# Attention output projection: order of the Strassen products, sums that form the weights, and operand tiles held in SBUF instead of being copied to DRAM

A Trainium2 kernel in Tile, reviewed for correctness before it was run.

## The reference

~~~python
import jax, jax.numpy as jnp
from jax import lax
import numpy as np
D_MODEL = 1024
BATCH = 1
SEQ = 1024
DEPTH = 2
N_MIXERS = 2
HEAD_DIM = 64
N_Q_HEADS = D_MODEL // HEAD_DIM
N_KV_HEADS = N_Q_HEADS // 4
GROUP = N_Q_HEADS // N_KV_HEADS
Q_DIM = N_Q_HEADS * HEAD_DIM
KV_DIM = N_KV_HEADS * HEAD_DIM
QKV_DIM = Q_DIM + 2 * KV_DIM
WINDOW = 128
BLOCK = 128
ROT_DIM = HEAD_DIM // 4
ROPE_THETA = 500000.0
NEG_INF = -1e30
HGRN_DK = 128
HGRN_HEADS = D_MODEL // HGRN_DK
HGRN_DV = D_MODEL // HGRN_HEADS
CHUNK = 64
D_FF = 4 * D_MODEL
NORM_EPS = 1e-5
N_ATTN_LAYERS = (DEPTH + N_MIXERS - 1) // N_MIXERS
N_HGRN_LAYERS = DEPTH // N_MIXERS
kernel_name = "hybrid_swa_sink_hgrn2_sqrelu"
def rmsnorm(x, gain):
    xf = x.astype(jnp.float32)
    y = xf * lax.rsqrt(jnp.mean(jnp.square(xf), axis=-1, keepdims=True) + NORM_EPS)
    return (y * gain.astype(jnp.float32)).astype(x.dtype)
def rotary_tables(positions):
    inv_freq = ROPE_THETA ** (-jnp.arange(0, ROT_DIM, 2, dtype=jnp.float32) / ROT_DIM)
    ang = positions.astype(jnp.float32)[..., None] * inv_freq
    return jnp.cos(ang), jnp.sin(ang)
def apply_partial_rotary(x, cos, sin):
    half = ROT_DIM // 2
    cos = cos.astype(x.dtype)
    sin = sin.astype(x.dtype)
    x1 = x[..., :half]
    x2 = x[..., half:ROT_DIM]
    return jnp.concatenate([x1 * cos - x2 * sin, x2 * cos + x1 * sin, x[..., ROT_DIM:]], axis=-1)
def sliding_window_attention(h, positions, w_qkv, b_qkv, sinks, w_o):
    bsz, seq, _ = h.shape
    nb = seq // BLOCK
    qkv = h @ w_qkv + b_qkv
    q = qkv[..., :Q_DIM].reshape(bsz, seq, N_KV_HEADS, GROUP, HEAD_DIM)
    k = qkv[..., Q_DIM:Q_DIM + KV_DIM].reshape(bsz, seq, N_KV_HEADS, HEAD_DIM)
    v = qkv[..., Q_DIM + KV_DIM:].reshape(bsz, seq, N_KV_HEADS, HEAD_DIM)
    cos, sin = rotary_tables(positions)
    q = apply_partial_rotary(q, cos[:, :, None, None, :], sin[:, :, None, None, :])
    k = apply_partial_rotary(k, cos[:, :, None, :], sin[:, :, None, :])
    qb = q.reshape(bsz, nb, BLOCK, N_KV_HEADS, GROUP, HEAD_DIM)
    def band(t):
        tp = jnp.pad(t, ((0, 0), (BLOCK, 0), (0, 0), (0, 0)))
        tp = tp.reshape(bsz, nb + 1, BLOCK, N_KV_HEADS, HEAD_DIM)
        return jnp.concatenate([tp[:, :-1], tp[:, 1:]], axis=2)
    kb = band(k)
    vb = band(v)
    scores = jnp.einsum('bnqkgd,bnskd->bnkgqs', qb, kb).astype(jnp.float32) * (HEAD_DIM ** -0.5)
    qi = jnp.arange(BLOCK)[:, None]
    kj = jnp.arange(2 * BLOCK)[None, :]
    delta = qi + BLOCK - kj
    key_pos = jnp.arange(nb)[:, None, None] * BLOCK + kj[None] - BLOCK
    mask = (delta >= 0) & (delta < WINDOW) & (key_pos >= 0)
    scores = jnp.where(mask[None, :, None, None], scores, NEG_INF)
    sink = sinks.astype(jnp.float32).reshape(1, 1, N_KV_HEADS, GROUP, 1, 1)
    m = jnp.maximum(jnp.max(scores, axis=-1, keepdims=True), sink)
    e = jnp.exp(scores - m)
    probs = e / (jnp.sum(e, axis=-1, keepdims=True) + jnp.exp(sink - m))
    out = jnp.einsum('bnkgqs,bnskd->bnqkgd', probs.astype(vb.dtype), vb)
    return out.reshape(bsz, seq, Q_DIM) @ w_o
def hgrn2_recurrence(h, lower_bound, w_in, g_norm, w_o):
    bsz, seq, _ = h.shape
    nc = seq // CHUNK
    q, f, i, g = jnp.split(h @ w_in, 4, axis=-1)
    q = jax.nn.silu(q.astype(jnp.float32))
    lb = lower_bound.astype(jnp.float32)
    forget = lb + (1.0 - lb) * jax.nn.sigmoid(f.astype(jnp.float32))
    k = 1.0 - forget
    log_f = jnp.log(forget)
    def to_chunks(t, d):
        return t.reshape(bsz, nc, CHUNK, HGRN_HEADS, d).transpose(1, 0, 3, 2, 4)
    xs = (to_chunks(q, HGRN_DK), to_chunks(k, HGRN_DK),
          to_chunks(i.astype(jnp.float32), HGRN_DV), to_chunks(log_f, HGRN_DK))
    causal = jnp.tril(jnp.ones((CHUNK, CHUNK), dtype=bool))
    def chunk_step(state, inp):
        qc, kc, vc, lc = inp
        b = jnp.cumsum(lc, axis=2)
        o_inter = jnp.einsum('bhtd,bhde->bhte', qc * jnp.exp(b), state)
        diff = b[:, :, :, None, :] - b[:, :, None, :, :]
        decay = jnp.exp(jnp.where(causal[None, None, :, :, None], diff, -jnp.inf))
        scores = jnp.einsum('bhtd,bhtsd,bhsd->bhts', qc, decay, kc)
        o_intra = jnp.einsum('bhts,bhse->bhte', scores, vc)
        b_last = b[:, :, -1]
        new_state = jnp.exp(b_last)[..., None] * state + jnp.einsum(
            'bhsd,bhse->bhde', kc * jnp.exp(b_last[:, :, None, :] - b), vc)
        return new_state, o_inter + o_intra
    state0 = jnp.zeros((bsz, HGRN_HEADS, HGRN_DK, HGRN_DV), jnp.float32)
    _, o = lax.scan(chunk_step, state0, xs)
    o = o.transpose(1, 0, 3, 2, 4).reshape(bsz, seq, HGRN_HEADS * HGRN_DV)
    o = rmsnorm(o, g_norm) * jax.nn.silu(g.astype(jnp.float32))
    return o.astype(h.dtype) @ w_o
def sqrelu_mlp(h, w_up, w_down):
    return jnp.square(jax.nn.relu(h @ w_up)) @ w_down
def setup_inputs(seed: int = 0) -> dict:
    key = jax.random.key(seed)
    ks = jax.random.split(key, 16)
    f32 = jnp.float32
    def nrm(k, shape, scale):
        return jax.random.normal(k, shape, f32) * scale
    x = jax.random.normal(ks[0], (BATCH, SEQ, D_MODEL), f32)
    positions = jnp.broadcast_to(jnp.arange(SEQ, dtype=jnp.int32)[None, :], (BATCH, SEQ))
    return {
        "x": x,
        "positions": positions,
        "mix_norm": 1.0 + nrm(ks[1], (DEPTH, D_MODEL), 0.02),
        "mlp_norm": 1.0 + nrm(ks[2], (DEPTH, D_MODEL), 0.02),
        "final_norm": 1.0 + nrm(ks[3], (D_MODEL,), 0.02),
        "attn_w_qkv": nrm(ks[4], (N_ATTN_LAYERS, D_MODEL, QKV_DIM), D_MODEL ** -0.5),
        "attn_b_qkv": nrm(ks[5], (N_ATTN_LAYERS, QKV_DIM), 0.02),
        "attn_sinks": nrm(ks[6], (N_ATTN_LAYERS, N_Q_HEADS), 0.5),
        "attn_w_o": nrm(ks[7], (N_ATTN_LAYERS, Q_DIM, D_MODEL), Q_DIM ** -0.5),
        "hgrn_w_in": nrm(ks[8], (N_HGRN_LAYERS, D_MODEL, 4 * D_MODEL), D_MODEL ** -0.5),
        "hgrn_g_norm": 1.0 + nrm(ks[9], (N_HGRN_LAYERS, HGRN_HEADS * HGRN_DV), 0.02),
        "hgrn_w_o": nrm(ks[10], (N_HGRN_LAYERS, HGRN_HEADS * HGRN_DV, D_MODEL), D_MODEL ** -0.5),
        "hgrn_lower_bounds": nrm(ks[11], (DEPTH, HGRN_HEADS * HGRN_DK), 0.1),
        "mlp_w_up": nrm(ks[12], (DEPTH, D_MODEL, D_FF), D_MODEL ** -0.5),
        "mlp_w_down": nrm(ks[13], (DEPTH, D_FF, D_MODEL), D_FF ** -0.5),
    }
def reference(x, positions, mix_norm, mlp_norm, final_norm, attn_w_qkv, attn_b_qkv, attn_sinks,
              attn_w_o, hgrn_w_in, hgrn_g_norm, hgrn_w_o, hgrn_lower_bounds, mlp_w_up, mlp_w_down):
    lbs = jnp.cumsum(jax.nn.softmax(hgrn_lower_bounds.astype(jnp.float32), axis=0), axis=0)
    lbs = lbs - lbs[0:1]
    for layer in range(DEPTH):
        j = layer // N_MIXERS
        h = rmsnorm(x, mix_norm[layer])
        if layer % N_MIXERS == 0:
            y = sliding_window_attention(h, positions, attn_w_qkv[j], attn_b_qkv[j],
                                         attn_sinks[j], attn_w_o[j])
        else:
            y = hgrn2_recurrence(h, lbs[layer], hgrn_w_in[j], hgrn_g_norm[j], hgrn_w_o[j])
        x = x + y.astype(x.dtype)
        h = rmsnorm(x, mlp_norm[layer])
        x = x + sqrelu_mlp(h, mlp_w_up[layer], mlp_w_down[layer]).astype(x.dtype)
    return rmsnorm(x, final_norm)
_drawn_inputs = setup_inputs
def setup_inputs(seed=0):
    import zlib
    import numpy as np
    out = dict(_drawn_inputs(seed))
    spreads = {}
    factors = {'mix_norm': 4.24,
     'final_norm': 8.943,
     'attn_sinks': 37.87,
     'hgrn_g_norm': 22.663,
     'hgrn_lower_bounds': 8.0,
     'mlp_norm': 5.717}
    for name, (base, spread) in spreads.items():
        noise = np.random.default_rng([zlib.crc32(name.encode()), seed]).standard_normal(out[name].shape)
        drawn = base * np.exp(spread * noise) if base else spread * noise
        out[name] = __import__('jax').numpy.asarray(drawn.astype(out[name].dtype))
    for name, factor in factors.items():
        out[name] = (out[name] * factor).astype(out[name].dtype)
    return out
~~~

## The kernel before

This version passed the check below.

Parts that the change does not touch are left out, as marked.

~~~python
import heapq
from contextlib import ExitStack
import numpy as np
import concourse.bass as bass
import concourse.tile as tile
from concourse import mybir
from concourse.masks import make_identity
F32 = mybir.dt.float32
F32R = mybir.dt.float32r
I32 = mybir.dt.int32
AF = mybir.ActivationFunctionType
ALU = mybir.AluOpType
AX = mybir.AxisListType
P = 128
T = 1024
D = 1024
KT = D // P
NH = 2
TH = T // NH
FF = 4096
MT = FF // P
EPS = 1e-5
N_PAR = 6 * KT
NHQ = 16
NG = 4
HD = 64
ROT = 16
NBLK = T // P
BPH = NBLK // NH
NEG = -1e30
INV_FREQ = [float(v) for v in np.float32(500000.0) ** (-np.arange(0, ROT, 2, dtype=np.float32) / np.float32(ROT))]
MAGIC = 12582912.0
TWO_PI = (6.28125, 2029.0 / 2**20, 2 * np.pi - 6.28125 - 2029.0 / 2**20)
PI_DOWN = float(np.float32(3.1415925))
BUFS = {"a": 60, "t": 18, "m": 6, "sm": 8, "wr": 6, "wh": 5, "wl": 5, "p": 4, "q": 4}
CH = 64
QB = 32
LEVELS = 5
NCH = 16
HOMES = "aaaaaaaaaaaa"
K_SPANS = ((-1, 3), (2, 6), (5, 8))
# ... lines 42 to 63 left out
class Buf:
# ... lines 65 to 72 left out
    def conflicts(self, part, writes):
        for k in self.keys(part):
            if k in self.writer:
                yield self.writer[k]
            if writes:
                yield from self.readers.get(k, ())
    def note(self, op, part, writes):
        if not writes:
            for k in part or (None,):
                self.readers.setdefault(k, []).append(op)
        elif part is None:
            self.writer, self.readers = {None: op}, {}
        else:
            for k in part:
                self.writer[k], self.readers[k] = op, []
    def handle(self):
        if self.tile is None:
            tag = f"{self.tag}_{self.slot}"
            self.tile = self.pool.tile(self.shape, self.dtype, tag=tag, name=self.name, bufs=1)
# ... lines 92 to 97 left out
ENGINES = ("SP", "PE", "ACT", "DVE", "Pool")
LATENCY = {
# ... lines 100 to 105 left out
WEIGH = 1.0
DRAIN = {"whole": 200.0, "columns": 200.0}
LOAD, STORE = 4200.0,3200.0
SUM = 6400.0
HALF = {"ACT": 125.0, "DVE": 105.0}
READERS = {"ACT": "DVE", "DVE": "ACT"}
TABLES = {AF.Sqrt: "sqrt", AF.Sin: "sin", AF.Exp: "exp", AF.Tanh: "exp"}
WAIT = 0.5
FIRST = {"SP": 700.0, "PE": 850.0, "ACT": 700.0, "DVE": 800.0, "Pool": 800.0}
TABLE, REUSE, PASSES = 1283.0, 200.0, 4
FULL = {512: 227.3, 256: 119.8}
LEAD = 100
BEHIND = 120
PAIR = slice(0, TH // 2), slice(TH // 2, TH)
WARM = 9
EVACUATE = 100
HK = KT // 2
INNER = 4, 4
FIRSTS = 2, 2
ORDER, AHEAD, HELD = (1, 5, 2, 6, 3, 7, 4), 2, (3, 7, 4)
class Schedule:
# ... lines 127 to 267 left out
    def backward(self, done):
# ... lines 269 to 309 left out
        for bufs in self.tags.values():
            bufs.sort(key=lambda b: min(place[op] for op in b.users))
    def order(self):
        best = None
        for k in range(PASSES):
# ... lines 315 to 324 left out
    def issue(self, lay_out):
        ops = self.order()
        lay_out()
        for op in ops:
            op.ways[op.engine][0]()
class Net:
    def __init__(self, ctx, tc, io):
# ... lines 332 to 335 left out
        self.pool = ctx.enter_context(tc.tile_pool(name="sb", bufs=1))
        self.pp = ctx.enter_context(tc.tile_pool(name="ps", bufs=1, space=bass.MemoryType.PSUM))
        self.dram = ctx.enter_context(tc.tile_pool(name="dr", bufs=1, space=bass.MemoryType.DRAM))
# ... lines 339 to 357 left out
    def tile(self, tag, bufs, shape, dt, pool=None):
        self.n += 1
        return self.s.tile(pool or self.pool, bufs, list(shape), dt, tag, f"{tag}{self.n}")
    def const(self, shape, dt=F32):
        return self.tile(f"c{self.n}", 1, shape, dt)
    def a(self, dt=F32, shape=(P, TH)):
        return self.tile("a", BUFS["a"], shape, dt)
    def t(self, dt=F32, shape=(P, TH), tag="t"):
        return self.tile(tag, BUFS[tag], shape, dt)
    def psum(self, tag="p"):
        return self.tile(tag, BUFS[tag], (P, TH), F32, self.pp)
# ... lines 369 to 374 left out
    def keep(self, v):
        d = self.tile(f"d{self.n}", 1, (P, TH), F32, self.dram)
# ... lines 377 to 432 left out
    def raw(self, src):
        r = self.tile("wr", BUFS["wr"], (P, TH), F32)
        self.dma(r, src, 4 * P * TH)
        return r
    def weight_split(self, z, first=0, engines=("ACT",), parts=False):
        hi, lo = (self.tile(tag, BUFS[tag], (P, TH), F32R) for tag in ("wh", "wl"))
# ... lines 439 to 468 left out
    def sum_squares(self, tiles, n=TH):
# ... lines 470 to 476 left out
        return acc
    def token_rstd(self, acc, inner=1.0, outer=1.0, n=TH, keep=False, more=(), busy=(0, 0)):
        ps = self.psum("q")
        nb = n // P
# ... lines 481 to 496 left out
        self.stt(z, v, -0.5 * outer, z, ALU.mult, ALU.mult, 4)
        if keep:
            y, r = self.const((P, BPH)), y
        else:
# ... lines 501 to 503 left out
    def lay_out(self):
        for v in (self.par, self.ones, self.ident, self.prev_mask, self.mean, self.eps, self.neg, *self.square[:1]):
            v.buf.handle()
        for tag in ("a", "t", "wr", "wh", "wl"):
            for k in range(BUFS[tag]):
                self.pool.tile([P, TH], F32, tag=f"{tag}_{k}", name=f"{tag}_first{k}", bufs=1)
# ... lines 510 to 533 left out
    def square_relu(self, m, hf, c, psum):
# ... lines 535 to 539 left out
        else:
# ... lines 541 to 545 left out
            self.s.add({"ACT": (on_act, 2 * (94 + TH * 0.834) + 150)}, [c], [c])
        self.hid[m, hf] = self.keep(r)
    def gained(self, which, kt, hf):
        u = self.t()
# ... lines 550 to 555 left out
    def begin(self, which):
        self.b, self.u = {k: [] for k in range(1, 8)}, []
        for kt in range(KT):
            u = self.gained(which, kt, 0)
            self.b[1 + kt // HK].append(self.split(u))
            self.u.append(self.keep(u))
            yield
    def finish(self, which, upper_first=False, keep=False):
        x, t, q01, q11 = self.b, [], [], []
        self.u3, self.u5 = [], []
# ... lines 566 to 569 left out
        def lower():
            for j in range(HK):
# ... lines 572 to 574 left out
                x[5].append(self.split(t[j]))
                if keep:
                    self.u5.append(self.keep(t[j]))
        def upper():
            for j in range(HK):
                q11.append(self.gained(which, j + HK, 1))
                x[3].append(self.split(q11[j]))
                if keep:
                    self.u3.append(self.keep(q11[j]))
        for part in (upper, lower) if upper_first else (lower, upper):
            part()
# ... lines 586 to 592 left out
        for j in range(HK):
            z = stored(j + HK)
            self.tt("any", z, z, t[j], ALU.subtract)
            x[4].append(self.split(z))
            if keep:
                self.u4.append(self.keep(z))
        return x
    def mlp_first(self, layer):
        self.layer, self.hid, self.y = layer, {}, {}
        yield from self.begin(2 + layer)
        if not layer:
            self.weigh(0)
    def mlp_second(self):
        self.first = [self.pair_first(m) for m in range(FIRSTS[self.layer])]
        x = self.finish(2 + self.layer, keep=True)
        if not self.layer:
            self.weigh(1)
        return x
    def product(self, ps, w, x, start, n=TH):
        more = {} if start else {"skip_group_check": True}
        for j in range(HK):
            c = slice(j * P, j * P + P)
            self.mm3(ps, (w[0][:, c], w[1][:, c]), x[j], start and j == 0, j == HK - 1, n, **more)
    def strassen_weights(self, first, second, done=(), inner=()):
# ... lines 617 to 622 left out
        self.tt("any", s4, a[0, 1], s2, ALU.subtract)
        order = [(1, a[0, 0]), (5, s1), (2, a[0, 1]), (6, s2), (3, s4), (7, s3), (4, a[1, 1])]
        order = [(name, z) for name, z in order if name not in done]
        own = {2: a[0, 1], 3: s4, 5: s1}
        for leaf, rows, names, places in inner:
            if rows:
                up, low = (z if isinstance(z, View) else own[z] if isinstance(z, int) else self.raw(z) for z in rows)
                upper, lower = self.t(tag="m"), self.t(tag="m")
                L, R = slice(0, 2 * P), slice(2 * P, TH)
# ... lines 632 to 636 left out
            for name, place in zip(names, places):
                order.insert(place, ((leaf, name), self.rows[leaf][name]))
        self.fourth, self.fifth = s4, s1
        w = {name: self.weight_split(z, 2 * P * (isinstance(name, tuple) and name[1] == "4")) for name, z in order}
        self.s.lead = 0
        return w
    def inner_operands(self, own, kept, homes, stream=False):
# ... lines 644 to 648 left out
        L, R = slice(0, 2 * P), slice(2 * P, TH)
# ... lines 650 to 660 left out
        if not homes:
            for name, parts in list(x.items()):
                x[name] = [self.tile(f"d{self.n}", 1, (P, TH), F32, self.dram) for _ in range(2)]
# ... lines 664 to 681 left out
    def inner_products(self, leaf, w, x, sums, steps, fresh=()):
        main, side = (self.psum()[:, : 2 * P] for _ in range(2))
        L, R = slice(0, 2 * P), slice(2 * P, TH)
# ... lines 685 to 708 left out
    def pair_first(self, m):
# ... lines 710 to 713 left out
        main, own, u1 = self.psum("q"), self.psum(), self.t()
        self.product(main, w[0], self.b[1], True)
        self.copy(u1, main)
        self.product(own, w[1], self.b[2], True)
        self.tt("DVE", u1, own, u1, ALU.add)
        self.square_relu(m, 0, u1, False)
        return main
    def pair(self, m, x, leaves):
# ... lines 722 to 726 left out
        if leaves and odd:
            inner.append((5, (self.fifth, 5), four, (5, 6, 7, 8)))
            inner.append((3, (self.fourth, 3), four if last else four[:2], (9, 12, 13, 14)))
            if last:
                inner.append((4, (up[m - 1 + half][:, TH:], up[m + half][:, TH:]), four, (12, 14, 16, 18)))
        elif leaves and m > INNER[self.layer] + 1:
            inner.append((4, (up[m - 2 + half][:, TH:], up[m - 1 + half][:, TH:]), four, (1, 3, 5, 7)))
            inner.append((3, (), four[2:], (2, 5)))
# ... lines 735 to 751 left out
        if leaves:
            if not begun:
                self.product(main, w[1], x[1], True)
                u1 = read(main)
                self.sums[2].append((m, u1))
            if odd and not begun:
                z2 = leaf(2, ((1, 2), (6, 5), (7, 3), (4,)))
                now = [[z2], [z2], [z2], [z2]]
            elif m > INNER[self.layer] + 1:
                z4, z3 = leaf(4, ((1, 2), (6, 5), (7, 3), (4,))), self.rest
                z3.send(w)
                now = [[z4, z3], [z4, z3], [z4], [z4]]
        elif not begun:
            own = self.psum()
            self.product(main, w[1], x[1], True)
            u1 = read(main)
            self.product(own, w[2], x[2], True)
            self.tt("DVE", u1, own, u1, ALU.add)
            self.square_relu(m, 0, u1, False)
        between(0)
        if not leaves:
            self.product(side, w[5], x[5], True)
            p5 = read(side)
        elif odd:
            early, p5 = (self.t() for _ in range(2))
            run(self.inner_products(5, w, self.quarters[5], [early, p5], ((1, 2), (6, 5), (7, 3), (4,)), (1, 6, 5, 4)))
# ... lines 778 to 780 left out
        between(1)
        self.product(main, w[6], x[6], False)
        u2 = read(main)
        if leaves:
# ... lines 785 to 789 left out
        else:
            self.product(side, w[3], x[3], False)
            self.tt("DVE", u2, side, u2, ALU.add)
            self.square_relu(m, 1, u2, False)
        between(2)
        if leaves and last:
            u3 = self.t()
            z4 = self.inner_products(4, w, self.quarters[4], [self.sums[4][-1][1], u3], ((1, 2), (6,), (5, 7), (3, 4)))
            next(z4)
        self.product(main, w[7], x[7], False)
        if leaves and last:
            next(z4)
# ... lines 802 to 811 left out
        if not leaves:
            self.product(main, w[4], x[4], False)
            self.square_relu(m + half, 0, main, True)
            return
        if odd and not begun:
            for n, u in self.sums[2][-2:]:
                self.square_relu(n, 0, u, False)
        elif m > INNER[self.layer] + 1:
            for n, u in self.sums[3][-3:-1]:
                self.square_relu(n, 1, u, False)
# ... lines 822 to 833 left out
    def mlp(self, cut):
        x = self.mlp_second()
        for m in range(MT // 2):
# ... lines 837 to 844 left out
            if self.layer and m == 1:
                self.weigh(0)
                self.weigh(1)
        yield from self.down(cut)
    def hidden(self, i, hf, p):
        z = self.t()
        self.dma(z, self.hid[p + i * MT // 2, hf], 4 * P * TH)
        return z
    def operands(self, name, p, T, S, held=False):
# ... lines 854 to 858 left out
        if name == 1:
            self.corner = a(0, 0), h(0, 0)
            w, x = self.corner
        elif name == 5:
            first, q00 = self.corner
            T[p] = x = sum_of(self.a(), h(0, 1), q00)
            w = self.t(tag="m")
            self.dma_sum(w, *(self.io["down"][self.layer, k, p, :, 1] for k in range(2)))
        elif name == 6:
            T[p] = x = sum_of(T[p], h(1, 1), T[p])
            w = S[p]
        elif name == 7:
            x = sum_of(self.t(), h(1, 1), h(0, 1))
            w = sum_of(self.t(tag="m"), a(0, 0), a(1, 0))
        elif name == 4:
            x = sum_of(T[p], h(1, 0), T[p])
            w = a(1, 1)
        elif name == 2:
            w, x = a(0, 1), h(1, 0)
            S[p] = sum_of(S[p], w, S[p])
# ... lines 879 to 979 left out
    def rope_tables(self):
# ... lines 981 to 1014 left out
        for z in (self.trig[0], self.trig[1], minus):
            d = self.tile(f"d{self.n}", 1, (P, n), F32, self.dram)
# ... lines 1017 to 1031 left out
    def attention_constants(self):
        self.sink = self.const((P, NHQ))
        self.dma(self.sink, self.io["sinks"].partition_broadcast(P), 4 * P * NHQ)
        W = NG * HD
# ... lines 1036 to 1048 left out
        self.dk = self.tile(f"d{self.n}", 1, (2 * NG * HD, T), F32, self.dram)
        self.dq = {(hf, gp): self.tile(f"d{self.n}", 1, (NHQ * HD, TH), F32, self.dram) for hf in range(NH) for gp in range(2)}
# ... lines 1051 to 1133 left out
    def qkv(self, hf, h, r, ahead=()):
        W = NG * HD
# ... lines 1136 to 1150 left out
                first, last = kt == 0, kt == KT - 1
                for b in range(BPH if cg == 0 else 0):
                    tok = slice(b * P, b * P + P)
                    hi = hh[:, tok].only(b // 2) if start else hh[:, tok]
                    self.mm3(vp[b // 2][:, b % 2 * W : b % 2 * W + W], (hi, hl[:, tok]), tuple(z[:, :W].only(0) if start else z[:, :W] for z in w), first and b % 2 == 0,
                             last, W, skip_group_check=True)
                sides = w if cg else [z[:, W:] for z in w]
                for m, ps in enumerate(qp if cg else kp):
                    self.mm3(ps, tuple(z[:, m * P : m * P + P] for z in sides), (hh, hl), first, last)
                yield
            if cg == 0:
                total = self.spread(r)
                for z, scale in zip(shares, (1.0, HD**-0.5)):
                    self.act(z, total, AF.Copy, scale=scale)
                self.keys(hf, kp, shares[0], self.table(hf, True))
                for b in range(BPH):
                    self.value(hf * BPH + b, vp[b // 2][:, b % 2 * W : b % 2 * W + W], r[:, b : b + 1])
                tables = self.table(hf, False)
            else:
                for m, ps in enumerate(qp):
                    self.queries(hf, cg - 1, m, ps, shares[1], tables)
    def value(self, n, ps, r):
        W = NG * HD
        if n % 2 == 0:
            self.v.append(self.a(F32, (P, 2, W)))
        v = self.v[n // 2][:, n % 2].only(n)
        self.stt(v, ps, r, self.bias_v, ALU.mult, ALU.add, W)
        if n % 2 == 0:
            self.dv.append(self.a(F32, (P, 2, W)))
        if n:
            before = self.v[(n - 1) // 2][:, (n - 1) % 2].only(n - 1)
            self.tt("any", self.dv[n // 2][:, n % 2].only(n), v, before, ALU.subtract, W)
    def attend(self, hf, out):
        blocks = range(hf * BPH, hf * BPH + BPH)
        for gp in range(NG // 2):
            stacks = [[self.a(F32R) for _ in range(4)] for _ in range(2)]
            for k, z in enumerate(sum(stacks, [])):
                self.dma(z.bitcast(F32), self.dq[hf, gp][k * P : k * P + P], 4 * P * TH, late=1000.0)
            for e in range(2):
                g = 2 * gp + e
                for j in range(2):
                    out[g, j] = self.a()
                sign = 1.0 if hf == gp else -1.0
                for n in blocks[::4]:
                    parts = []
                    for b in range(n, n + 4):
                        parts.append(self.attend_block(g, b, stacks[e]))
                        yield
                    self.values(g, n, parts, out, sign)
    def values(self, g, n, parts, out, sign):
        both = [y for block in parts for y, v in block]
        po = [self.psum("q").rearrange("p (h s) -> p h s", h=2) for _ in range(2)]
        for b, block in enumerate(parts):
            for k, (y, v) in enumerate(block):
                for rr in range(2):
                    self.mm(po[b // 2][rr * HD : rr * HD + HD, :, b % 2 * P : b % 2 * P + P], v, y[:, 2 * rr : 2 * rr + 2],
                            k == 0, k == len(block) - 1, 2 * P, 2.0, "columns", both)
        for b in range(2):
            for j in range(2):
                self.act(out[g, j][:, b * 2 * P : b * 2 * P + 2 * P].only(n + 2 * b), po[b][:, j], AF.Copy, 2 * P, scale=sign)
    def attend_block(self, g, n, stacks):
        i = (n >= 3) + (n >= 6)
        c = slice((n - 1 - K_SPANS[i][0]) * P, (n + 1 - K_SPANS[i][0]) * P)
        tok = slice((n % BPH) * P, (n % BPH) * P + P)
        ks, kl = self.ks[i][g].only(*((m, k) for m in (n - 1, n) for k in (0, HD))), self.kl[i][g].only(n - 1, n, "o")
        m = self.t(F32, (P, 4, P + 2), "m")
        self.ts("Pool", m[:, :, P : P + 1], self.sink[:, 4 * g : 4 * g + 4].unsqueeze(2), 1.0, None, ALU.mult, None, 4)
        scores = [self.psum("q").rearrange("p (h s) -> p h s", h=2) for _ in range(2)]
        for h in range(4):
            self.mm(scores[h // 2][:, h % 2], stacks[h][:, tok], ks[:, c], h % 2 == 0, False, 2 * P)
        for h in range(4):
            self.mm(scores[h // 2][:, h % 2], stacks[h][:, tok], kl[:, c], False, h % 2 == 1, 2 * P)
        for jj, ps in enumerate(scores):
            mj = m[:, 2 * jj : 2 * jj + 2, :P].only(jj)
            self.copy(mj, ps[:, :, P:], 2 * P)
            prev = ps[:, :, :P] if n else self.neg.unsqueeze(2).to_broadcast([P, 2, P])
            mask = self.prev_mask.unsqueeze(1).to_broadcast([P, 2, P])
            self.op("DVE", self.nc.vector.copy_predicated, [mj], [mask, prev], 70 + 2 * P * 1.04, mj, mask, prev)
        mx, den = self.t(F32, (P, 4), "sm"), self.t(F32, (P, 4), "sm")
        self.op("DVE", self.nc.vector.tensor_reduce, [mx], [m], 610, mx, m[:, :, : P + 1], AX.X, ALU.max, negate=True)
        for j in range(4):
            mj = m[:, j, : P + 1].only(f"e{j}")
            self.act(mj, mj, AF.Exp, P, bias=mx[:, j : j + 1], accum=den[:, j : j + 1].only(j))
        self.op("DVE", self.nc.vector.reciprocal, [den], [den], 100, den, den)
        self.tt("any", m[:, :, :P], m[:, :, :P], den.unsqueeze(2).to_broadcast([P, 4, P]), ALU.mult)
        pt = self.psum("q").rearrange("p (h s) -> p h s", h=4)
        for j in range(4):
            self.transpose(pt[:, j], m[:, j, :P])
        own, v = self.t(F32, (P, 4, P)), self.v[n // 2].only(n)[:, n % 2, g * HD : g * HD + HD]
        mask = self.own_t.unsqueeze(1).to_broadcast([P, 4, P])
        if n:
            y = self.t(F32, (P, 4, P))
            self.copy(y, pt)
            self.tt("any", own, y, mask, ALU.mult)
            parts = [(y, self.v[(n - 1) // 2].only(n - 1)[:, (n - 1) % 2, g * HD : g * HD + HD]),
                     (own, self.dv[n // 2].only(n)[:, n % 2, g * HD : g * HD + HD])]
        else:
            self.tt("DVE", own, pt, mask, ALU.mult)
            parts = [(own, v)]
        return parts
    def proj_weight(self, name, p, kept):
        a = lambda i, k: self.io["wo"][k, p, :, i]
        self.s.lead = LEAD
        if name in (1, 2, 4):
            z = self.raw(a(*{1: (0, 0), 2: (0, 1), 4: (1, 1)}[name]))
        elif name == 7:
            z = self.t(tag="m")
            self.dma_sum(z, a(0, 0), a(1, 0))
        else:
            if name == 5:
                z = kept[p] = self.a()
                self.dma_sum(z, a(1, 0), a(1, 1))
            else:
                z = kept[p]
                self.dma_add(z, a(0, 0) if name == 6 else a(0, 1))
        w = self.weight_split(z)
        self.s.lead = 0
        return w
    def o_proj(self, out, b):
        kept, ready, p1, p5, later, x = {}, {}, [], [], [], {k: [] for k in range(1, 8)}
        order = [(name, p) for name in (1, 2, 5, 6, 3, 7, 4) for p in range(HK)]
        main = [self.psum() for _ in range(HK)]
        b00, n10 = b
        for p in range(HK):
            x[1].append(self.split(b00[p]))
            b00[p] = self.keep(b00[p])
        for p in range(HK):
            x[2].append(self.split(n10[p], sign=-1.0))
            n10[p] = self.keep(n10[p])
        def product(name, bank, start, stop=True):
            more = {} if start else {"skip_group_check": True}
            todo = order.index((name, 0))
            for p in range(HK):
                for q in order[: todo + p + 1 + 1]:
                    if q not in ready:
                        ready[q] = self.proj_weight(*q, kept)
                w = ready[name, p]
                for m in range(HK):
                    c = slice(m * P, m * P + P)
                    self.mm3(bank[m], (w[0][:, c], w[1][:, c]), x[name][p], start and p == 0, p == HK - 1, **more)
                yield
        def residual(m, hf):
            z = self.a()
            self.dma(z, self.io["x"][hf, m], 4 * P * TH)
            return z
        yield from product(1, main, True)
        for m in range(HK):
            z = self.a()
            self.copy(z, main[m])
            p1.append(z)
        yield from product(2, main, False)
        for m in range(HK):
            z = self.x[m][0] = residual(m, 0)
            self.tt("DVE", z, main[m], z, ALU.add)
            self.copy(main[m], p1[m], psum=False)
        n01, n10k = [out[1][0 + p // 2, p % 2] for p in range(HK)], n10
        t, n01k = n01, [self.keep(z) for z in n01]
        for p in range(HK):
            self.dma_add(t[p], b00[p])
            x[5].append(self.split(t[p]))
        yield from product(5, main, False)
        for m in range(HK):
            z = p1[m]
            self.tt("DVE", z, main[m], z, ALU.subtract)
            p5.append(z)
        yield
        b11 = [out[1][2 + p // 2, p % 2] for p in range(HK)]
        for p in range(HK):
            self.dma_add(t[p], b11[p])
            x[6].append(self.split(t[p], sign=-1.0))
            x[3].append(self.split(b11[p]))
        for p in range(HK):
            self.dma_add(t[p], n10k[p])
            x[4].append(self.split(t[p]))
            self.dma_add(b11[p], n01k[p])
            x[7].append(self.split(b11[p]))
        yield from product(6, main, False)
        for m in range(HK):
            z = self.a()
            self.copy(z, main[m])
            self.dma_add(z, self.io["x"][1, m])
            later.append(z)
        side = [self.psum("q") for _ in range(HK)]
        yield from product(3, side, True)
        for m in range(HK):
            self.x[m][1] = later[m]
            self.tt("DVE", later[m], side[m], later[m], ALU.add)
        later = []
        yield from product(7, main, False)
        for m in range(HK):
            z = self.a()
            self.tt("DVE", z, p5[m], main[m], ALU.subtract)
            self.dma_add(z, self.io["x"][0, m + HK])
            later.append(z)
        for m in range(HK):
            z = self.x[m + HK][1] = residual(m + HK, 1)
            self.tt("DVE", z, z, main[m], ALU.subtract)
        yield from product(4, side, True)
        for m in range(HK):
            z = self.x[m + HK][0] = later[m]
            self.tt("DVE", z, z, side[m], ALU.subtract)
        yield
    def attention(self, layer):
        self.v, self.dv, self.ks, self.kl = [], [], [None] * 3, [None] * 3
        out = [{}, {}]
        ahead = self.first_loads()
        h = [self.scaled(layer, 0)]
        self.attention_constants()
        run(self.qkv(0, *h[0], ahead))
        self.load_x([1])
        h.append(self.scaled(layer, 1))
        interleave(self.attend(0, out[0]), self.qkv(1, *h[1]), 16, 24)
        tiles = [[out[0][2 * k + p // 2, p % 2] for p in range(HK)] for k in range(2)]
        proj, first = self.o_proj(out, tiles), self.mlp_first(layer)
        for k, _ in enumerate(self.attend(1, out[1])):
            if k % 4 < 3 or k == 15:
                next(proj)
        for k in range(14):
            next(proj)
            if k % 3 == 2:
                next(first)
        run(proj)
        run(first)
    def hgrn_constants(self):
        bounds = self.const((P, 2 * KT))
        self.dma(bounds, self.io["lb"], 4 * P * 2 * KT)
        l0, l1 = (bounds[:, i * KT : i * KT + KT] for i in range(2))
        top, e0, e1, lb = (self.const((P, KT)) for _ in range(4))
        self.tt("DVE", top, l0, l1, ALU.max, KT)
        for e, l in ((e0, l0), (e1, l1)):
            self.tt("DVE", e, l, top, ALU.subtract, KT)
            self.act(e, e, AF.Exp, KT)
        self.tt("DVE", lb, e0, e1, ALU.add, KT)
        self.op("DVE", self.nc.vector.reciprocal, [lb], [lb], 100, lb, lb)
        self.tt("DVE", e0, e0, lb, ALU.mult, KT)
        self.tt("DVE", e1, e1, lb, ALU.mult, KT)
        self.tt("DVE", lb, e0, e1, ALU.add, KT)
        self.tt("DVE", lb, lb, e0, ALU.subtract, KT)
        self.f_mul, self.f_add = self.const((P, KT)), self.const((P, KT))
        self.ts("DVE", self.f_mul, lb, -0.5, 0.5, ALU.mult, ALU.add, KT)
        self.tt("DVE", self.f_add, self.f_mul, lb, ALU.add, KT)
        nc = self.nc
        si, ti, bits = (self.t(I32, (P, QB)) for _ in range(3))
        self.op("Pool", nc.gpsimd.iota, [si], [], 300, si, pattern=[[0, QB]], base=0, channel_multiplier=1)
        self.op("Pool", nc.gpsimd.iota, [ti], [], 300, ti, pattern=[[1, QB]], base=0, channel_multiplier=0)
        self.ts("DVE", si, si, QB - 1, None, ALU.bitwise_and, None, QB)
        self.tt("DVE", bits, si, ti, ALU.bitwise_xor, QB)
        self.diag = self.const((P, QB))
        self.ts("DVE", self.diag, bits, 0, None, ALU.is_equal, None, QB)
        self.level_mask = []
        for lg in range(LEVELS):
            mask, later = self.const((P, QB), I32), self.t(I32, (P, QB))
            self.ts("DVE", mask, bits, lg, None, ALU.logical_shift_right, None, QB)
            self.ts("DVE", mask, mask, 1, None, ALU.is_equal, None, QB)
            self.ts("DVE", later, ti, 1 << lg, None, ALU.bitwise_and, None, QB)
            self.ts("DVE", later, later, 0, None, ALU.is_gt, None, QB)
            self.tt("DVE", mask, mask, later, ALU.mult, QB)
            self.level_mask.append(mask)
    def put_by(self, views):
        return [self.keep(v.bitcast(F32)) for v in views]
    def take_back(self, kept):
        views = [self.a(F32R) for _ in kept]
        for v, k in zip(views, kept):
            self.dma(v.bitcast(F32), k, 4 * P * TH)
        return views
    def fetched(self, operands):
        return [self.take_back(z) if isinstance(z, list) else z for z in operands]
    def two_first(self, which, e, x):
        self.s.lead = LEAD
        w = [self.weight_split(self.raw(self.io["win"][which[0], e][:, c : c + TH])) for c in (0, TH)]
        self.s.lead = 0
        main, own, y0 = self.psum(), self.psum(), self.t()
        self.product(main, w[0], x[1], True)
        self.copy(y0, main)
        self.product(own, w[1], x[2], True)
        self.tt("DVE", y0, own, y0, ALU.add)
        return main, y0
    def two(self, which, e, x, out, begun=None):
        w = self.strassen_weights(*(self.io["win"][i, e] for i in which), (1, 2) if begun else ())
        main, y0 = begun or (self.psum(), self.t())
        side, own = self.psum(), begun or self.psum()
        y1, z0, z1 = (self.t() for _ in range(3))
        out += [(y0, y1), (z0, z1)]
        if not begun:
            self.product(main, w[1], x[1], True)
            self.copy(y0, main)
        yield
        self.product(side, w[5], self.fetched(x[5]), True)
        self.copy(z1, side)
        yield
        self.product(main, w[6], x[6], False)
        self.copy(y1, main)
        yield
        if not begun:
            self.product(own, w[2], x[2], True)
            self.tt("DVE", y0, own, y0, ALU.add)
        yield
        self.product(main, w[7], x[7], False)
        self.tt("DVE", z1, main, z1, ALU.add)
        yield
        self.product(side, w[3], self.fetched(x[3]), False)
        self.tt("DVE", y1, side, y1, ALU.add)
        yield
        self.product(main, w[4], x[4], False)
        self.copy(z0, main)
        yield
# ... lines 1457 to 1460 left out
    def gates(self, e, x, rs, r, out, begun):
        y = []
        yield from self.two((0, 3), e, x, y, begun[0])
        qs, gs = (list(z) for z in y)
        for hf in range(NH):
            for z in (qs[hf], gs[hf]):
# ... lines 1467 to 1471 left out
                else:
                    qs[hf] = [self.t() for _ in range(2)]
                    for i, c in enumerate(PAIR):
                        self.stt(self.fours(qs[hf][i])[:, :, 1:3].only("q"), self.pairs(u[:, c]), 1.0, self.pairs(z[:, c]), ALU.add, ALU.mult, TH // 2)
            gs[hf] = self.keep(gs[hf])
        y = []
        yield from self.two((1, 2), e, x, y, begun[1])
        fs, vs = (list(z) for z in y)
        ks = [self.t() for _ in range(NH)]
        for hf in range(NH):
# ... lines 1482 to 1489 left out
            for c in range(BPH):
                self.act(v[:, c * P : c * P + P].only(c), ps[:, c * P : c * P + P], AF.Copy, P, scale=rs[hf][:, c : c + 1])
            vs[hf] = self.keep(v)
        out += zip(qs, fs, ks, gs, vs)
    def recurrence(self, e, gates, totals, out):
        nc = self.nc
        NC = NH * BPH
# ... lines 1497 to 1510 left out
        def merge(lg, part):
            H = 1 << lg
# ... lines 1513 to 1685 left out
    def out_operands(self, e, hf, g, x):
# ... lines 1687 to 1690 left out
        if hf == 0:
            put(1 if e < HK else 2, g)
            self.beside = g
        elif e < HK:
            self.tt("any", self.beside, g, self.beside, ALU.subtract)
            put(5, self.beside)
            self.later.append((self.keep(self.beside), self.keep(g)))
        else:
            t, q = (self.back(z) for z in self.later[p])
# ... lines 1700 to 1706 left out
    def out_weight(self, name, p, kept):
        a = lambda i, k: self.io["wg"][k, p, :, i]
        self.s.lead = LEAD
        if name == 1:
            z = kept[1, p] = self.raw(a(0, 0))
        elif name == 5:
            low, high, first = self.raw(a(1, 0)), self.a(), kept[1, p]
            self.dma(high, a(1, 1), 4 * P * TH)
# ... lines 1715 to 1718 left out
            self.tt("any", kept[7, p], first, low, ALU.subtract)
        elif name == 2:
            z = kept[3, p] = self.a()
            self.dma(z, a(0, 1), 4 * P * TH)
        elif name == 3:
            z = kept[3, p]
            self.tt("any", z, z, kept[6, p], ALU.subtract)
# ... lines 1726 to 1730 left out
    def hgrn_out(self, x, totals):
        kept, y, r = {}, {}, [self.a() for _ in range(NH)]
        order = [(name, p) for name in ORDER for p in range(HK)]
        ready = {}
        def operand(name, p):
# ... lines 1736 to 1738 left out
        def products(name, bank, start, apart=False):
            todo = order.index((name, 0))
            for p in range(HK):
                for q in order[: todo + p + 1 + AHEAD]:
                    if q not in ready:
                        ready[q] = operand(*q)
# ... lines 1745 to 1787 left out
    def spill(self, hf):
        for kt in range(KT):
            self.x[kt][hf] = self.keep(self.x[kt][hf])
    def hgrn_first(self, layer):
        run(self.begin(layer))
        self.rs = [self.token_rstd(self.sum_squares([self.x[kt][0] for kt in range(KT)]), keep=True)]
        self.spill(0)
    def hgrn(self, layer):
        self.hgrn_constants()
        x, r = self.finish(layer, True), [self.a() for _ in range(NH)]
        begun = [self.two_first(which, 0, x) for which in ((0, 3), (1, 2))]
        self.rs.append(self.token_rstd(self.sum_squares([self.x[kt][1] for kt in range(KT)]), keep=True))
        for y, z in zip(r, self.rs):
            self.copy(y, self.spread(z))
# ... lines 1802 to 1890 left out
def build(arrays, phases):
    import concourse.bacc as bacc
    nc = bacc.Bacc("TRN2", target_bir_lowering=False, num_devices=1)
    io = {
        k: nc.dram_tensor(f"in_{k}", a.shape, mybir.dt.from_np(a.dtype), kind="ExternalInput").ap()
        for k, a in arrays.items()
    }
    io["out"] = nc.dram_tensor("out", (NH, KT, P, TH), F32, kind="ExternalOutput").ap()
# ... lines 1899 to 1912 left out
def kernel(**inputs):
    from concourse.bass_utils import run_bass_kernel_spmd
    arrays = layout({k: np.asarray(v) for k, v in inputs.items()})
    nc = build(arrays, network)
# ... lines 1917 to 1920 left out
~~~

## The change

The output projection computes its seven Strassen-Winograd products in the order 1, 2, 5, 3, 6, 7, 4, so that product 3, whose right operand is the untouched `b11`, runs while the sums for the other operands are formed. The weight of product 3 is summed straight from its four DRAM blocks, so it no longer extends the accumulation that serves products 5 and 6. The attention outputs `b00`, `n10` and `n01` stay in SBUF: `b00` becomes the running sum `t`, and `n01` and `n10` are added to it by accumulating DMA. This removes twelve stores to DRAM.

~~~diff
--- before.py
+++ after.py
@@ -1252,32 +1252,29 @@
         a = lambda i, k: self.io["wo"][k, p, :, i]
         self.s.lead = LEAD
         if name in (1, 2, 4):
             z = self.raw(a(*{1: (0, 0), 2: (0, 1), 4: (1, 1)}[name]))
-        elif name == 7:
+        elif name == 5:
+            z = kept[p] = self.a()
+            self.dma_sum(z, a(1, 0), a(1, 1))
+        elif name == 6:
+            z = kept[p]
+            self.dma_add(z, a(0, 0))
+        else:
             z = self.t(tag="m")
-            self.dma_sum(z, a(0, 0), a(1, 0))
-        else:
-            if name == 5:
-                z = kept[p] = self.a()
-                self.dma_sum(z, a(1, 0), a(1, 1))
-            else:
-                z = kept[p]
-                self.dma_add(z, a(0, 0) if name == 6 else a(0, 1))
+            self.dma_sum(z, a(0, 0), a(1, 0), *((a(1, 1), a(0, 1)) if name == 3 else ()))
         w = self.weight_split(z)
         self.s.lead = 0
         return w
     def o_proj(self, out, b):
         kept, ready, p1, p5, later, x = {}, {}, [], [], [], {k: [] for k in range(1, 8)}
-        order = [(name, p) for name in (1, 2, 5, 6, 3, 7, 4) for p in range(HK)]
+        order = [(name, p) for name in (1, 2, 5, 3, 6, 7, 4) for p in range(HK)]
         main = [self.psum() for _ in range(HK)]
         b00, n10 = b
         for p in range(HK):
             x[1].append(self.split(b00[p]))
-            b00[p] = self.keep(b00[p])
         for p in range(HK):
             x[2].append(self.split(n10[p], sign=-1.0))
-            n10[p] = self.keep(n10[p])
         def product(name, bank, start, stop=True):
             more = {} if start else {"skip_group_check": True}
             todo = order.index((name, 0))
             for p in range(HK):
@@ -1302,12 +1299,12 @@
         for m in range(HK):
             z = self.x[m][0] = residual(m, 0)
             self.tt("DVE", z, main[m], z, ALU.add)
             self.copy(main[m], p1[m], psum=False)
-        n01, n10k = [out[1][0 + p // 2, p % 2] for p in range(HK)], n10
-        t, n01k = n01, [self.keep(z) for z in n01]
+        n01 = [out[1][p // 2, p % 2] for p in range(HK)]
+        t = b00
         for p in range(HK):
-            self.dma_add(t[p], b00[p])
+            self.dma_add(t[p], n01[p])
             x[5].append(self.split(t[p]))
         yield from product(5, main, False)
         for m in range(HK):
             z = p1[m]
@@ -1319,20 +1316,20 @@
             self.dma_add(t[p], b11[p])
             x[6].append(self.split(t[p], sign=-1.0))
             x[3].append(self.split(b11[p]))
         for p in range(HK):
-            self.dma_add(t[p], n10k[p])
+            self.dma_add(t[p], n10[p])
             x[4].append(self.split(t[p]))
-            self.dma_add(b11[p], n01k[p])
+            self.dma_add(b11[p], n01[p])
             x[7].append(self.split(b11[p]))
+        side = [self.psum("q") for _ in range(HK)]
+        yield from product(3, side, True)
         yield from product(6, main, False)
         for m in range(HK):
             z = self.a()
             self.copy(z, main[m])
             self.dma_add(z, self.io["x"][1, m])
             later.append(z)
-        side = [self.psum("q") for _ in range(HK)]
-        yield from product(3, side, True)
         for m in range(HK):
             self.x[m][1] = later[m]
             self.tt("DVE", later[m], side[m], later[m], ALU.add)
         later = []
~~~

## The check

The check is the build for the chip, then a run in the instruction-level simulator with its race detector on. The run must end, and the outputs must be finite and agree with the reference within bounds. The ways it can end:

A. it passes
B. a data race: two accesses to the same memory (SBUF, PSUM or DRAM) that nothing orders, a PSUM bank conflict among them
C. a semaphore race: a wait that different increments can meet, or an increment or clear that is not ordered with a wait and can change what the wait sees
D. deadlock or hang: instructions wait on each other for ever, whether the build finds the cycle, the simulator stops, or the run times out
E. NaN or inf turns up in an output or on the way
F. wrong values: finite, but they differ from the reference by more than the check allows
G. a read of memory that was never written or still holds another tile's data, or an access out of bounds
H. the build refuses the kernel: no space, an operand or instruction that the hardware rules do not allow, or a check of the builder such as low-precision accumulation
I. the chip stops the program with an error

## The review, before the run

**Algebra of the operands.** Before, `t` was `n01` and gained `b00`, `b11` and the stored `n10` in turn. Now `t = b00` gains `n01`, `b11` and `n10`. The states at the three splits are unchanged: x[5] = b00+n01, x[6] = −(b00+n01+b11), x[4] = the sum of all four.

x[3] is split from `b11` before `self.dma_add(b11[p], n01[p])`, and x[7] after it. `n01` is no longer a destination, so its value there is the original one that `n01k` used to save. Both x[1] splits of `b00` precede its first overwrite in program order, and `Buf.conflicts` orders a whole-tile write behind those readers.

**Weights.** Before, product 3 used ((a10+a11)+a00)+a01 through `kept[p]`. Now it uses a00+a10+a11+a01 in an `m` tile. The terms are the same and only the rounding order differs. `kept[p]` is created by 5 and extended by 6, and 5 precedes 6 in `order`. Product 7 is unchanged. `dma_sum` must take four sources; its body is not shown, and its visible calls pass two.

**Order of the products.** `main` holds P1+P5 when `p5` is read. Product 6 then adds to it, and `later` copies P1+P5+P6. `side` holds P3 and is added to `later`. Products 3 and 6 use different banks, so swapping them leaves the sums unchanged. `product(4, side, True)` still comes after the last read of P3. `todo` comes from `order.index`, so weight prefetch follows the new list.

**Generator steps.** Each product still yields four times. Nine steps of `proj` have been taken at k = 10, when groups 0 and 1 of `out[1]` have been emitted (before k = 4 and k = 8). The thirteenth step stops at the bare `yield`, before `b11` is read. Group 3 is emitted when `attend` ends. `mlp_first` reads x[0..3][0] in the interleaved steps, and these are set after product 2, as before.

**`a` slots (60).** Eight tiles of `b00` and `n10` live longer. These are estimates in program order:
- At the first step: x[1] and x[2] 16, `b00`/`n10` 8, keys for spans 1 and 2 about 16, values and differences about 5, stacks 8. That is about 53.
- At k = 10: x[5] 8, stacks 8, keys 6, values 5, p1 and residual 8, `n01` 4, `b00`/`n10` 8, kept 2. That is about 49.
- In the last operand loop: x[6] and x[3] 16, the four operand groups 16, a transient 4, p5 and residual 8, kept 4. That is about 48, and each trip frees as many tiles as it takes.

All fit, though the split and key tiles are partly inferred from hidden code.

**PSUM `q` (4 slots).** This deserves the least trust. `side` takes all four slots. Its p = 0 products need only group 2 (`out[1][2, 0]`), while group 3 still needs `q` for its scores. If slots went to whichever operation is ready first, product 3 could take them all and then wait for group 3 for ever.

In program order `side` comes after all attention. `bufs.sort(key=lambda b: min(place[op] for op in b.users))` indicates that slots are given in a kept order per tag, under which a feasible order cannot block. The old version had the same exposure, because its product 3 also needed only `b11` and weights that run ahead.

**`m`, `wh`, `wl`.** At most two weights are ahead in program order, and attention uses one `m` per block. Six and five slots suffice.

**DMA.** Accumulating from an SBUF source into an SBUF tile already occurred as `dma_add(t[p], b11[p])`. Both ends are F32. The Trainium skill's DMA page ("DMA: Bandwidth & Descriptors") says that an accumulate must wait for earlier accesses to its bytes. Here those orders come from tile dependencies, since every access goes through a tracked view.

**Uninitialised reads.** Every element of `out[g, j]` is written by `values` before it is added. The changed lines create no tile without a user.

**Numerics.** Only one four-term F32 weight sum is reassociated, which is negligible.

Chances: A 87%, B 1%, C 0.5%, D 4%, E 0.5%, F 1.5%, G 1%, H 4%, I 0.5%.
Forecast: A

## The result

The version passed the check.

## An earlier try

An earlier version of this change gave wrong values:

~~~text
output 0 (1, 1024, 1024): relative error 9.584e-01 (under 2e-2 is asked for); farthest at (0, 962, 731): -5.701450824737549 for 38.367454528808594
~~~

From that version to this one:

~~~diff
--- before.py
+++ after.py
@@ -1247,28 +1247,27 @@
         else:
             self.tt("DVE", own, pt, mask, ALU.mult)
             parts = [(own, v)]
         return parts
     def proj_weight(self, name, p, kept):
         a = lambda i, k: self.io["wo"][k, p, :, i]
         self.s.lead = LEAD
         if name in (1, 2, 4):
             z = self.raw(a(*{1: (0, 0), 2: (0, 1), 4: (1, 1)}[name]))
-        elif name == 7:
+        elif name == 5:
+            z = kept[p] = self.a()
+            self.dma_sum(z, a(1, 0), a(1, 1))
+        elif name == 6:
+            z = kept[p]
+            self.dma_add(z, a(0, 0))
+        else:
             z = self.t(tag="m")
-            self.dma_sum(z, a(0, 0), a(1, 0))
-        else:
-            if name == 5:
-                z = kept[p] = self.a()
-                self.dma_sum(z, a(1, 0), a(1, 1))
-            else:
-                z = kept[p]
-                self.dma_add(z, a(0, 0) if name == 6 else a(0, 1))
+            self.dma_sum(z, a(0, 0), a(1, 0), *((a(1, 1), a(0, 1)) if name == 3 else ()))
         w = self.weight_split(z)
         self.s.lead = 0
         return w
     def o_proj(self, out, b):
         kept, ready, p1, p5, later, x = {}, {}, [], [], [], {k: [] for k in range(1, 8)}
         order = [(name, p) for name in (1, 2, 5, 3, 6, 7, 4) for p in range(HK)]
         main = [self.psum() for _ in range(HK)]
         b00, n10 = b
         for p in range(HK):
~~~

## Which parts matter

Each of these was run through the same check:

- the change without its part at lines 1256 to 1265 (from `elif name == 7:`) of the kernel before: gave wrong values ("output 0 (1, 1024, 1024): relative error 9.584e-01 (under 2e-2 is asked for); farthest at (0, 962, 731): -5.701450824737549 for 38.367454528808594")
- the change without its part at lines 1333 to 1334 (from `side = [self.psum("q") for _ in range(HK)]`) of the kernel before: passed the check

## Why

The weights of products 5, 6 and 3 decide the result. The old branch built them as one chain in `kept[p]`: product 5 stored a10+a11, product 6 added a00, and product 3 added a01 on top. That chain is right only if the weights are formed in the order 5, 6, 3. The change sets `order` to `(1, 2, 5, 3, 6, 7, 4)`, and `product` forms weights by walking `order` and calling `self.proj_weight(*q, kept)`.

With the old branch and the new order, product 3 takes `self.dma_add(z, a(0, 0) if name == 6 else a(0, 1))` first and gets a10+a11+a01, without a00. Product 6 then adds a00 and gets all four blocks, with a01 too many. Both weights are initialised, finite and properly ordered, so only the numbers show the slip.

The earlier try had exactly that `proj_weight`, which is the only difference between it and the passing version. It failed with `relative error 9.584e-01`. The run without the part at lines 1256 to 1265 gave the same message.

The version that passes cuts the chain. Product 3 sums its own four blocks in an `m` tile: `self.dma_sum(z, a(0, 0), a(1, 0), *((a(1, 1), a(0, 1)) if name == 3 else ()))`. `kept[p]` now passes only from 5 to 6, and 5 precedes 6 in `order`. The pass also shows that `dma_sum` accepts four sources.

Once its weight stands alone, product 3 may come before or after product 6. It starts afresh in `side` while product 6 accumulates in `main`, and `later[m]` receives P3 only after both. The run without the part at lines 1333 to 1334 keeps those two lines at the old place, and it passed. If the earlier call stayed as well, product 3 was computed twice, each time with `start` true. The printed result does not say whether it did.

The operand sums hold by where the old values live. `t = b00` is now the running sum. It gains `n01`, `b11` and `n10`, and the splits for x[5], x[6] and x[4] fall at the same three states as before. `n01` is no longer a destination of `dma_add`, so `self.dma_add(b11[p], n01[p])` adds the original value for x[7]. Keeping `t = n01` while dropping the copy `n01k` would have added the full running sum there (not run). x[1] is split from `b00` and x[3] from `b11` before either is overwritten; `Buf.conflicts` yields the earlier readers of a written part.

The generator count still fits. `n01` is read on the ninth step of `proj`, at k = 10. Groups 0 and 1 of `out[1]` are emitted before k = 4 and k = 8. `b11` is read on the fourteenth step, after the loop over `attend` has ended.

Space holds too: twelve stores are gone and eight tiles of `b00` and `n10` live longer, and the build accepted the kernel. How many of the 60 `a` slots stay free is not shown. Nor do the runs show how close product 3 comes to blocking attention on the four `q` slots; the deciding scheduler code is left out, and the runs show no more than that their own schedules finish.

## On a chip

As before, `t[p]` is added to three times by accumulating DMA; two of those sources, and the one added to `b11[p]`, now lie in SBUF instead of DRAM. The Trainium skill's page "DMA: Bandwidth & Descriptors" says that a write landing inside an accumulate's read and write is lost unless the earlier DMA's semaphore has been waited for. The simulator pass supports that ordering, but no chip run is shown. Whether the removed stores and the new order save time on a chip rests on nothing shown.

## The review in hindsight

The forecast was right. The deciding step was to write out the weights: "Before, product 3 used ((a10+a11)+a00)+a01 through `kept[p]`. Now it uses a00+a10+a11+a01 in an `m` tile", followed by "`kept[p]` is created by 5 and extended by 6, and 5 precedes 6 in `order`". That is the difference between the failing try and the passing version.

The review gave least trust to the `q` slots; the pass shows that this schedule finishes, and says nothing about the margin there. The one part whose removal is shown to break the check is the weight code. The review checked that the new weights are right without saying that the new `order` makes the old accumulation wrong, so the two edits must go together. It also left open whether `dma_sum` takes four sources; the pass answers that.

## What to carry to other kernels

When a change reorders steps, look for values built up in place across those steps, and write out the contents at each step in the new order. Here the old weight chain under the new order gave finite, wrong numbers, which only the comparison with the reference reported. Giving the moved step its own sum removes its dependence on that chain, while the steps left on the chain must keep their order; after that, leaving the two lines of the old call in place still passed.
